# A change to a kernel

A Trainium2 kernel in Tile. Each change is traced through the code before it is run; then its result is given, and at the end why.

## The inputs

From the reference program:

~~~python
D_MODEL = 1024
BATCH = 1
SEQ = 512
DEPTH = 2
GRID_W = 64
CTX_LEN = 256
N_MIXERS = 2
N_MOD = 6
EPS = 1e-6
D_RNN = 1280
RG_BLOCKS = 10
RG_BLOCK_W = D_RNN // RG_BLOCKS
CONV_W = 4
CONV_PAD_L = 2
CONV_PAD_R = CONV_W - 1 - CONV_PAD_L
RG_C = 8.0
RG_A_MIN = 0.9
RG_A_MAX = 0.999
ML_HEADS = 8
ML_DQK = D_MODEL // (2 * ML_HEADS)
ML_DV = D_MODEL // ML_HEADS
ML_CHUNK = 64
ML_QK_W = ML_HEADS * ML_DQK
ML_V_W = ML_HEADS * ML_DV
ML_IN_W = 2 * ML_QK_W + ML_V_W + D_MODEL + 4 * ML_HEADS
ML_FGATE_BIAS_LO = 3.0
ML_FGATE_BIAS_HI = 6.0
N_GROUPS = 4
EXPERTS_PER_GROUP = 8
N_EXPERTS = N_GROUPS * EXPERTS_PER_GROUP
TOP_K = 2
D_EXPERT = 512
MOE_BLOCK = 128
kernel_name = 'bidir_rglru_mlstm_hier_moe_prefix_dit'
~~~

The reference program's inputs, by name, type and shape:

~~~text
x: float32 [1, 512, 1024]
c: float32 [1, 1024]
ctx: float32 [1, 256, 1024]
c_ctx: float32 [1024]
l0_ada_w: float32 [1024, 6144]
l0_ada_b: float32 [6144]
l0_norm1_g: float32 [1024]
l0_norm2_g: float32 [1024]
l0_rg_w_in: float32 [1024, 2560]
l0_rg_conv_w: float32 [4, 1280]
l0_rg_conv_b: float32 [1280]
l0_rg_w_a: float32 [2, 10, 128, 128]
l0_rg_b_a: float32 [2, 1280]
l0_rg_w_x: float32 [2, 10, 128, 128]
l0_rg_b_x: float32 [2, 1280]
l0_rg_lambda: float32 [2, 1280]
l0_rg_w_out: float32 [1280, 1024]
l0_moe_w_grp: float32 [1024, 4]
l0_moe_b_grp: float32 [4]
l0_moe_w_exp: float32 [1024, 32]
l0_moe_b_exp: float32 [32]
l0_moe_w_gate: float32 [32, 1024, 512]
l0_moe_w_up: float32 [32, 1024, 512]
l0_moe_w_down: float32 [32, 512, 1024]
l1_ada_w: float32 [1024, 6144]
l1_ada_b: float32 [6144]
l1_norm1_g: float32 [1024]
l1_norm2_g: float32 [1024]
l1_ml_w_in: float32 [1024, 3104]
l1_ml_b_gates: float32 [32]
l1_ml_norm_g: float32 [1024]
l1_ml_w_out: float32 [1024, 1024]
l1_moe_w_grp: float32 [1024, 4]
l1_moe_b_grp: float32 [4]
l1_moe_w_exp: float32 [1024, 32]
l1_moe_b_exp: float32 [32]
l1_moe_w_gate: float32 [32, 1024, 512]
l1_moe_w_up: float32 [32, 1024, 512]
l1_moe_w_down: float32 [32, 512, 1024]
final_norm_g: float32 [1024]
~~~

## The kernel

This version passes the check below. Parts that the changes do not touch are left out, as marked.

~~~python
from contextlib import ExitStack
import concourse.bass as bass
import concourse.tile as tile
from concourse import mybir
F32 = mybir.dt.float32
F32R = mybir.dt.float32r
BF = mybir.dt.bfloat16
I32 = mybir.dt.int32
AF = mybir.ActivationFunctionType
OP = mybir.AluOpType
AX = mybir.AxisListType
PSUM = bass.MemoryType.PSUM
ET = mybir.EngineType
P = 128
D = 1024
KD = D // P
SEQ = 512
CTX = 256
NTOK = SEQ + CTX
NT0 = NTOK // P
# ... lines 21 to 26 left out
NE = 32
NG = 4
EG = 8
F = 512
CAP = 64
NPAIR = NE // 2
BIG = 1.0e30
class Net:
    def __init__(self, tc, A, out):
        self.tc, self.nc, self.A, self.out = tc, tc.nc, A, out
        nc = self.nc
        self.mod = nc.dram_tensor("mod_rows", (2, 4, 2, D), F32, kind="Internal").ap()
        self.hd = [nc.dram_tensor(f"h2_rows{l}", ((NT0 if l == 0 else 4) * P + 1, D), F32, kind="Internal").ap()
                   for l in range(2)]
    def consts(self, ctx):
        tc, nc = self.tc, self.nc
        cp = ctx.enter_context(tc.tile_pool(name="consts", bufs=1))
        self.cp = cp
        jp = cp.tile([P, P], F32, name="jp")
        nc.gpsimd.iota(jp, pattern=[[1, P]], base=0, channel_multiplier=-1, allow_small_or_imprecise_dtypes=True)
        self.ident = cp.tile([P, P], F32, name="ident")
        nc.vector.tensor_scalar(self.ident, jp, 0.0, None, op0=OP.is_equal)
        self.identb = cp.tile([P, P], BF, name="identb")
        nc.vector.tensor_scalar(self.identb, jp, 0.0, None, op0=OP.is_equal)
        self.before = cp.tile([P, P], BF, name="before")
        nc.vector.tensor_scalar(self.before, jp, 0.0, None, op0=OP.is_gt)
        self.onesb = cp.tile([P, P], BF, name="onesb")
        nc.vector.memset(self.onesb, 1.0)
        self.sel = cp.tile([P, 2], F32, name="sel")
        nc.vector.tensor_reduce(self.sel, self.ident.rearrange("p (j i) -> p i j", i=32)[:, 0:2, :], AX.X, OP.add)
        self.esel = cp.tile([12, 12, 32], F32, name="esel")
        nc.vector.memset(self.esel, 0.0)
        nc.vector.tensor_copy(self.esel[:, :, 0:2], self.ident[0:12, 0:12].unsqueeze(2).to_broadcast([12, 12, 2]))
        self.cT = cp.tile([P, KD, 32], F32, name="cT")
        nc.vector.memset(self.cT, 0.0)
        self.modT = cp.tile([P, 2, 2, KD, 2], F32, name="modT")
# ... lines 63 to 70 stand in the diff
        self.ada_b = cp.tile([12, 2, 512], F32, name="ada_b")
    def ada_cond(self):
        tc, nc, A = self.tc, self.nc, self.A
        for l in range(2):
            nc.sync.dma_start(self.ada_b[:, l, :], A[f"l{l}_ada_b"].rearrange("(n f) -> n f", f=512))
        with tc.tile_pool(name="cond", bufs=1) as p, tc.tile_pool(name="condp", bufs=1, space=PSUM) as pp:
            cr = p.tile([16, P], F32, name="cr")
            nc.sync.dma_start(cr[0:8, :], A["c"].rearrange("b (k d) -> (b k) d", d=P))
            nc.sync.dma_start(cr[8:16, :], A["c_ctx"].rearrange("(k d) -> k d", d=P))
            cs = p.tile([16, P], F32, name="cs")
            nc.scalar.activation(cs, cr, AF.Silu)
            pt = pp.tile([P, 16], F32, name="pt")
            nc.tensor.transpose(pt, cs, self.ident[0:16, 0:16])
            nc.vector.tensor_copy(self.cT[:, :, 0:2], pt.rearrange("p (i k) -> p k i", i=2))
    def ada_load(self, l, n, pool, tag="ws"):
        w = pool.tile([P, KD, 256], F32, name=tag)
        self.nc.sync.dma_start(w, self.A[f"l{l}_ada_w"][:, n * 256:(n + 1) * 256].rearrange("(k p) f -> p k f", p=P))
        return w
    def ada_mm(self, l, n, w, psum, work):
        nc, A = self.nc, self.A
        v, q = divmod(n, 4)
        ps = psum.tile([P, 512], F32, name="pg")
# ... lines 93 to 99 left out
        nc.scalar.activation(part, ps[:, 0:256], AF.Copy)
        ps2 = psum.tile([P, 512], F32, name="pg")
        if v < 2:
# ... lines 103 to 108 left out
            else:
                g = self.g1T[l][:, 2 * q:2 * q + 2].unsqueeze(2).to_broadcast([P, 2, 2])
                nc.vector.scalar_tensor_tensor(o, src, 1.0, g, op0=OP.add, op1=OP.mult)
        else:
            nc.tensor.matmul(ps2[0:2, 0:256], self.sel, part, start=True, stop=True)
            row = work.tile([2, 256], F32, name="mrow", bufs=1)
            if v == 4:
                g2 = work.tile([2, 256], F32, name="g2row", bufs=1)
                g = A[f"l{l}_norm2_g"]
                nc.sync.dma_start(g2, bass.AP(tensor=g.tensor, offset=g.offset + q * 256, ap=[[0, 2], [1, 256]]))
                nc.vector.scalar_tensor_tensor(row, ps2[0:2, 0:256], 1.0, g2, op0=OP.add, op1=OP.mult)
# ... lines 120 to 122 left out
    def mod_bcast(self, t, l, v, i):
        src = self.mod[l, v, i]
        self.nc.sync.dma_start(t, bass.AP(tensor=src.tensor, offset=src.offset, ap=[[0, P], [1, D]]))
    def rstd(self, ss, n, width):
        nc = self.nc
        nc.vector.tensor_scalar(ss[:, 0:n], ss[:, 0:n], 1.0 / width, EPS, op0=OP.mult, op1=OP.add)
        nc.scalar.activation(ss[:, 0:n], ss[:, 0:n], AF.Sqrt)
        nc.vector.reciprocal(ss[:, 0:n], ss[:, 0:n])
    def norm_T(self, l, xt, hhi, hlo, lat_perm, psum, work):
        nc = self.nc
        ss = work.tile([P, NT0], F32, name="ss")
        xn = work.tile([P, NT0, D], F32, name="xn")
        for t in range(NT0):
            nc.scalar.activation(xn[:, t, :], xt[:, t, :], AF.Square, accum_out=ss[:, t:t + 1])
        self.rstd(ss, NT0, D)
        for t in range(NT0):
            nc.vector.tensor_scalar(xn[:, t, :], xt[:, t, :], ss[:, t:t + 1], None, op0=OP.mult)
        for k in range(KD):
            pt = psum.tile([P, 2, 512], F32, name="pa")
# ... lines 142 to 158 left out
    def rg_small(self, l=0):
        tc, nc, A = self.tc, self.nc, self.A
        cp = self.cp
        svT = cp.tile([P, 126], F32, name="svT")
        self.g1T = [svT[:, 0:8], svT[:, 118:126]]
        with tc.tile_pool(name="sv", bufs=1) as p, tc.tile_pool(name="svp", bufs=1, space=PSUM) as pp:
# ... lines 165 to 172 left out
            pt = pp.tile([P, 126], F32, name="ptsv")
# ... lines 174 to 198 left out
    def rg_mixer(self, ctx_y):
        tc, nc, A = self.tc, self.nc, self.A
        self.y = ctx_y.tile([P, NB, NTOK], F32, name="yrg")
        with ExitStack() as st:
            hp = st.enter_context(tc.tile_pool(name="h0", bufs=1))
            wsp = st.enter_context(tc.tile_pool(name="ws", bufs=3))
            hhi = hp.tile([P, KD, NTOK], F32R, name="hhi")
            hlo = hp.tile([P, KD, NTOK], F32R, name="hlo")
            pa = st.enter_context(tc.tile_pool(name="pa", bufs=2, space=PSUM))
            pb = st.enter_context(tc.tile_pool(name="pb", bufs=2, space=PSUM))
            with tc.tile_pool(name="n0", bufs=1) as wk:
# ... lines 210 to 213 left out
                nxt = self.ada_load(0, 0, wsp), self.ada_load(0, 1, wsp)
                for n in range(8):
                    w, nxt = nxt[0], nxt[1:]
                    if n + 2 < 8:
                        nxt = nxt + (self.ada_load(0, n + 2, wsp),)
# ... lines 219 to 221 left out
            with tc.tile_pool(name="m0", bufs=2) as wk, tc.tile_pool(name="m1", bufs=1) as w1:
# ... lines 223 to 226 left out
                def proj(wt, c):
                    hi = wk.tile([P, KD, P], F32R, name="whi")
                    lo = wk.tile([P, KD, P], F32R, name="wlo")
# ... lines 230 to 238 left out
                def stage_a(s, w):
                    for c in range(2):
                        b = 2 * s + c
                        ps = proj(w, c)
                        up = wk.tile([P, 773], F32, name="up")
# ... lines 244 to 257 left out
                def stage_b(s, wg):
                    q4, a4, i4 = [], [], []
                    for c in range(2):
                        b = 2 * s + c
                        u = uc[b]
                        def gate(m):
                            ps = pb.tile([P, 1024], F32, name="pg")
# ... lines 265 to 267 left out
                        for d in range(2):
                            v = d * NB + b
                            ps = gate(2 * d)
                            tr = wk.tile([P, NTOK], F32, name="tr")
# ... lines 272 to 332 left out
    def rg_out(self, x):
# ... lines 334 to 336 left out
        with tc.tile_pool(name="ro", bufs=1) as w1, tc.tile_pool(name="ro2", bufs=2) as wk, \
                tc.tile_pool(name="rop", bufs=4, space=PSUM) as pp:
# ... lines 339 to 342 left out
            gt = w1.tile([P, 2, D], F32, name="gt1")
# ... lines 344 to 356 left out
    def moe_prep(self, l, x, NT, rt):
        tc, nc, A = self.tc, self.nc, self.A
        off = NT0 - NT
        hd = self.hd[l]
        lg = rt.tile([P, NT, 36], F32, name="lg")
        with ExitStack() as st:
            w1 = st.enter_context(tc.tile_pool(name="mp1", bufs=1))
            wk = st.enter_context(tc.tile_pool(name="mp2", bufs=2))
            pp = st.enter_context(tc.tile_pool(name="mpp", bufs=2, space=PSUM))
# ... lines 366 to 381 left out
            for t in range(NT):
# ... lines 383 to 391 left out
                hT = wk.tile([P, KD, P], F32, name="h2T")
                for a in range(2):
                    pt = pp.tile([P, 4, P], F32, name="pt")
# ... lines 395 to 415 left out
            nc.gpsimd.iota(pos, pattern=[[1, NE]], base=0, channel_multiplier=0,
                           allow_small_or_imprecise_dtypes=True)
# ... lines 418 to 436 left out
            o2 = w1.tile([P, NT, NE], F32, name="o2")
            first(e1, NE, o2, m2, "b")
            V.tensor_sub(m2, m2, m1)
            nc.scalar.activation(m2, m2, AF.Exp)
            V.tensor_scalar(m1, m2, 1.0, None, op0=OP.add)
# ... lines 442 to 444 left out
            wt = w1.tile([P, NT, NE], F32, name="wt")
            V.tensor_mul(wt, o1, bc(m1, NE))
            V.tensor_mul(e1, o2, bc(m2, NE))
            V.tensor_add(wt, wt, e1)
            asg = w1.tile([P, NT, NE], BF, name="asg")
            V.tensor_add(asg, o1, o2)
            cum = w1.tile([P, NT, NE], BF, name="cum")
# ... lines 452 to 454 left out
            tot = w1.tile([P, NE], BF, name="tot")
            V.tensor_add(tot, cum[:, NT - 1, :], asg[:, NT - 1, :])
            pr = pp.tile([P, NT, NE], F32, name="pt")
            nc.tensor.matmul(pr, self.before, asg, start=True, stop=False)
            nc.tensor.matmul(pr, self.onesb, cum, start=False, stop=True)
            pc = pp.tile([P, NE], F32, name="pl")
            nc.tensor.matmul(pc, self.onesb, tot, start=True, stop=True)
            self.cnt = rt.tile([1, NE + NPAIR], I32, name="cnt")
            V.tensor_copy(self.cnt[:, 0:NE], pc[0:1, :])
            V.tensor_reduce(self.cnt[:, NE:], pc[0:1, :].rearrange("p (a b) -> p a b", b=2), AX.X, OP.max)
            self.rk = rt.tile([P, NE, NT], F32, name="rk")
            rkv = self.rk.rearrange("p e t -> p t e")
            V.scalar_tensor_tensor(rkv, pr, 1.0, asg, op0=OP.add, op1=OP.mult)
            V.tensor_scalar(self.rk, self.rk, -1.0, None, op0=OP.add)
            self.tb = rt.tile([P, NT, 2], BF, name="tb")
            for t in range(NT):
                nc.gpsimd.memset(self.tb[:, t, 0:1], float(P * t))
            V.tensor_scalar(self.tb[:, :, 1:2], self.pidx.unsqueeze(1).to_broadcast([P, NT, 1]), 1.0, None, op0=OP.add)
            self.wp = rt.tile([P, NT, NE, 3], BF, name="wp")
            for j in range(3):
                V.tensor_copy(self.wp[:, :, :, j], wt)
                if j < 2:
                    V.tensor_sub(wt, wt, self.wp[:, :, :, j])
    def moe(self, l, x, NT, wring, nring):
        tc, nc, A = self.tc, self.nc, self.A
        off = NT0 - NT
        hd = self.hd[l]
        V = nc.vector
        with ExitStack() as st:
            rt = st.enter_context(tc.tile_pool(name="rt", bufs=1))
            pieces = {}
            def piece(name, e, h):
                w = wring.tile([P, 4, F], F32, name="wring")
                if name == "down":
                    w = w.rearrange("p a b -> p (a b)").rearrange("p (j d) -> p j d", j=2)
                    src = A[f"l{l}_moe_w_down"][e, h * 256:(h + 1) * 256, :].rearrange("(p j) d -> p j d", j=2)
                else:
                    src = A[f"l{l}_moe_w_{name}"][e, h * 512:(h + 1) * 512, :].rearrange("(p j) f -> p j f", j=4)
                nc.sync.dma_start(w, src)
                pieces[name, e, h] = w
            order = []
            for p in range(NPAIR):
                for h in range(2):
                    for n in ("gate", "up"):
                        for i in range(2):
                            order.append((n, 2 * p + i, h))
                for h in range(2):
                    for i in range(2):
                        order.append(("down", 2 * p + i, h))
            self.moe_prep(l, x, NT, rt)
# ... lines 505 to 511 stand in the diff
            gt = w1.tile([P, len(conds), D], F32, name="gt2b")
# ... lines 513 to 591 stand in the diff
                    for n, ps in (("gate", pg), ("up", pu)):
                        for j in range(4):
                            for i in range(2):
# ... lines 595 to 720 stand in the diff
        tc, nc, A = self.tc, self.nc, self.A
        V = nc.vector
        W = A["l1_ml_w_in"]
        self.qT = sp.tile([P, 4, SEQ], F32, name="qT")
        self.kT = sp.tile([P, 4, SEQ], F32, name="kT")
        self.kt = sp.tile([P, NT0, 512], F32, name="kt")
        self.v1 = sp.tile([P, NT0, 8, 129], F32, name="v1")
        self.og = sp.tile([P, 4, D], F32, name="og")
        self.li = sp.tile([64, NTOK], F32, name="li")
        self.lf = sp.tile([64, NTOK], F32, name="lf")
        nc.gpsimd.memset(self.v1[:, :, :, 128:129], 1.0)
        with ExitStack() as st:
            hp = st.enter_context(tc.tile_pool(name="h1", bufs=1))
            wsp = st.enter_context(tc.tile_pool(name="ws1", bufs=2))
            hhi = hp.tile([P, KD, NTOK], F32R, name="hhi")
            hlo = hp.tile([P, KD, NTOK], F32R, name="hlo")
            pa = st.enter_context(tc.tile_pool(name="pa1", bufs=2, space=PSUM))
            pb = st.enter_context(tc.tile_pool(name="pb1", bufs=2, space=PSUM))
            with tc.tile_pool(name="n1", bufs=1) as wk:
                self.norm_T(1, x, hhi, hlo, True, pa, wk)
            with tc.tile_pool(name="i1", bufs=2) as wk, tc.tile_pool(name="i2", bufs=1) as w1:
                ng = w1.tile([P, D], F32, name="ng")
                g = A["l1_ml_norm_g"]
                nc.sync.dma_start(ng, bass.AP(tensor=g.tensor, offset=g.offset, ap=[[0, P], [1, D]]))
                def load(c0, n):
                    w = wsp.tile([P, KD, n], F32, name="ws")
                    nc.sync.dma_start(w, W[:, c0:c0 + n].rearrange("(k p) f -> p k f", p=P))
                    return w
                def split(w, n=256):
                    parts = []
                    for a in range(2):
                        hi = wk.tile([P, 4, n], F32R, name="whi", bufs=3)
                        lo = wk.tile([P, 4, n], F32R, name="wlo", bufs=3)
                        self.split(hi, lo, w[:, 4 * a:4 * a + 4, :], nc.gpsimd)
                        parts.append((hi, lo))
                    return parts
                def chan(ps, parts, c, t0, t1):
                    for k in range(KD):
                        hi, lo = parts[k // 4]
                        for j, (w, h) in enumerate(((hi, hhi), (hi, hlo), (lo, hhi))):
                            nc.tensor.matmul(ps, w[:, k % 4, c * P:(c + 1) * P], h[:, k, t0:t1],
                                             start=k == 0 and j == 0, stop=k == KD - 1 and j == 2)
                def toks(ps, parts, t):
                    for k in range(KD):
                        hi, lo = parts[k // 4]
                        for j, (w, h) in enumerate(((hi, hhi), (hi, hlo), (lo, hhi))):
                            nc.tensor.matmul(ps, h[:, k, t * P:(t + 1) * P], w[:, k % 4, :],
                                             start=k == 0 and j == 0, stop=k == KD - 1 and j == 2)
                wg0 = w1.tile([P, KD, 32], F32, name="wg0")
# ... lines 770 to 775 left out
                wgp = wsp.tile([P, KD, 4, 32], F32, name="ws")
# ... lines 777 to 780 left out
                chan(ps[:, 1, :], parts, 0, CTX, NTOK)
                chan(ps[:, 0, 256:512], parts, 0, 0, CTX)
# ... lines 783 to 819 left out
    def ml_att(self, st, yT):
        tc, nc = self.tc, self.nc
        V = nc.vector
        w1 = st.enter_context(tc.tile_pool(name="at1", bufs=1))
# ... lines 824 to 826 left out
        ppw = st.enter_context(tc.tile_pool(name="atw", bufs=2, space=PSUM))
# ... lines 828 to 833 left out
        V.tensor_scalar(ab, ab, 1.0, None, op0=OP.add)
        nc.scalar.activation(ab, ab, AF.Ln)
        V.scalar_tensor_tensor(lf, lf, 0.0, ab, op0=OP.min, op1=OP.subtract)
# ... lines 837 to 841 left out
        for d, (a, z) in enumerate(dirs):
            sg = 1 if d == 0 else -1
# ... lines 844 to 869 left out
        for src, dst, o, n in ((wst, sT, 0, NT0), (r, rT, CTX, 4), (emn, eT, 0, 4)):
            pt = ppw.tile([P, 512], F32, name="pw")
# ... lines 872 to 874 left out
        for t in range(4):
            pt = ppw.tile([P, 512], F32, name="pw")
# ... lines 877 to 893 left out
        wk = st.enter_context(tc.tile_pool(name="at2", bufs=2))
        C = w1.tile([P, 2, 4, 4, 129], F32, name="C")
        for d in range(2):
            seq = [(0, 1)] + ([(2,), (3,), (4,)] if d == 0 else [(5,), (4,), (3,)])
            for i, ts in enumerate(seq):
# ... lines 899 to 912 left out
                for b in range(4):
# ... lines 914 to 916 left out
                    else:
                        cp = cn - 1 if d == 0 else cn + 1
# ... lines 919 to 922 left out
        nc.gpsimd.iota(jp, pattern=[[1, P]], base=0, channel_multiplier=-1, allow_small_or_imprecise_dtypes=True)
# ... lines 924 to 926 left out
        for h in range(8):
            b, q0 = h // 2, 64 * (h % 2)
            ps = pps.tile([P, 512], F32, name="ps")
# ... lines 930 to 932 left out
            pd = []
# ... lines 934 to 945 left out
            for cp in range(2):
# ... lines 947 to 959 left out
                for j in range(2):
                    c = 2 * cp + j
                    V.tensor_scalar(hs[:, c, h, :], po[:, j, 0:128], den[:, j, 0:1], None, op0=OP.mult)
                    V.scalar_tensor_tensor(hs[:, c, h, :], po[:, j, 129:257], den[:, j, 1:2], hs[:, c, h, :],
                                           op0=OP.mult, op1=OP.add)
        for c in range(4):
# ... lines 966 to 968 left out
            V.tensor_reduce(ss, sq, AX.X, OP.add)
            self.rstd(ss, 8, P)
            V.tensor_mul(sq, hs[:, c], ss.unsqueeze(2).to_broadcast([P, 8, P]))
            V.tensor_mul(sq.rearrange("p h e -> p (h e)"), sq.rearrange("p h e -> p (h e)"), self.og[:, c, :])
            for a in range(2):
                pt = ppw.tile([P, 4, P], F32, name="pw")
                for k in range(4):
                    nc.tensor.transpose(pt[:, k, :], sq[:, 4 * a + k, :], self.ident)
                for k in range(4):
                    dst = yT[:, 4 * a + k, :].rearrange("p (r w) -> p r w", w=GRID_W)[:, :, 16 * c:16 * c + 16]
                    nc.scalar.activation(dst, pt[:, k, :].rearrange("p (w r) -> p r w", r=ROWS), AF.Copy)
    def ml_out(self, x, yT):
        tc, nc, A = self.tc, self.nc, self.A
        with tc.tile_pool(name="mo", bufs=1) as w1, tc.tile_pool(name="mo2", bufs=2) as wk, \
                tc.tile_pool(name="mop", bufs=4, space=PSUM) as pp:
            wo = w1.tile([P, KD, D], F32, name="wo1")
# ... lines 985 to 987 left out
            gt = w1.tile([P, D], F32, name="gt11")
            self.mod_bcast(gt, 1, 0, 0)
            for t in range(4):
                for h in range(2):
                    ps = pp.tile([P, 512], F32, name="po1")
                    for k in range(KD):
                        nc.tensor.matmul(ps, yT[:, k, t * P:(t + 1) * P], wo[:, k, h * 512:(h + 1) * 512],
                                         start=k == 0, stop=k == KD - 1)
                    tmp = wk.tile([P, 512], F32, name="tmp1")
                    nc.vector.tensor_mul(tmp, ps, gt[:, h * 512:(h + 1) * 512])
                    xs = x[:, 2 + t, h * 512:(h + 1) * 512]
                    nc.vector.tensor_add(xs, xs, tmp)
    def final(self, x):
        tc, nc, A = self.tc, self.nc, self.A
        with tc.tile_pool(name="fin", bufs=2) as wk, tc.tile_pool(name="fin1", bufs=1) as w1:
            fg = w1.tile([P, D], F32, name="fg")
            g = A["final_norm_g"]
            nc.sync.dma_start(fg, bass.AP(tensor=g.tensor, offset=g.offset, ap=[[0, P], [1, D]]))
            for t in range(4):
                xs = x[:, 2 + t, :]
                y = wk.tile([P, D], F32, name="yf")
                ss = wk.tile([P, 1], F32, name="ssf")
                nc.scalar.activation(y, xs, AF.Square, accum_out=ss)
                self.rstd(ss, 1, D)
                nc.vector.scalar_tensor_tensor(y, xs, ss, fg, op0=OP.mult, op1=OP.mult)
                nc.sync.dma_start(self.out[0, t * P:(t + 1) * P, :], y)
def body(tc, A, out, upto=None, dbg=None):
    nc = tc.nc
    with ExitStack() as ctx:
        n = Net(tc, A, out)
        n.consts(ctx)
        n.ada_cond()
        n.rg_small()
        ypool = tc.tile_pool(name="ypool", bufs=1, side="right")
        yp = ypool.__enter__()
        n.rg_mixer(yp)
        xp = ctx.enter_context(tc.tile_pool(name="xp", bufs=1))
        x = xp.tile([P, NT0, D], F32, name="xres")
        n.rg_out(x)
        ypool.__exit__(None, None, None)
# ... lines 1028 to 1035 stand in the diff
        lat = lambda a: a.rearrange("(t p) d -> p t d", p=P)
        sp = tc.tile_pool(name="store", bufs=1, side="right")
        store = sp.__enter__()
        n.ml_in(x, store)
        with tc.tile_pool(name="yTp", bufs=1) as yTp:
            yT = yTp.tile([P, KD, SEQ], F32, name="yT")
            with ExitStack() as st:
                n.ml_att(st, yT)
            n.ml_out(x, yT)
        sp.__exit__(None, None, None)
        if upto == "ml":
            nc.sync.dma_start(lat(dbg["x"]), x[:, 2:6, :])
            return
        with tc.tile_pool(name="wring2", bufs=14) as wring:
            n.moe(1, x, 4, wring, 14)
# ... lines 1051 to 1059 left out
_INS.append("final_norm_g")
def kernel(**inputs):
# ... lines 1062 to 1070 left out
    out = nc.dram_tensor("out_0_dram", (1, SEQ, D), F32, kind="ExternalOutput").ap()
# ... lines 1072 to 1075 left out
~~~

## The check

Each version is built for the chip and then run in the instruction-level simulator with its race detector on. The run must end, and the outputs must be finite and agree with the reference within bounds. A version can fail by a data race, a semaphore race, a deadlock, NaN or inf, wrong values, a read of memory that it has not written, or a refusal by the build. The simulator fills memory that was never written with NaN and refuses most reads of bytes that still belong to an earlier tile. Tile gives a tile its slot at its first write; tiles of one tag take their slots in the order in which the code first writes them, while other ready work may be reordered; a deadlock over slots is found when the kernel is built. The race detector takes semaphore waits and drains, with what follows from them, as order. Queue order serves between TensorE's matmuls and transposes, except in the row-tile case below; on another engine it does not order a compute instruction's write after an earlier compute instruction's read, whatever the distance. It also counts as data races, when nothing orders them, two engines on one PSUM bank and 32-partition quadrant, reads included; two matmuls from different row tiles of one tiling mode into one bank and quadrant; and two Pool instructions in which different Q7 cores both read or both write the same 16 partitions, the cores being counted from each operand's start partition. A wait on an engine's compute instruction covers its earlier compute instructions. Most reads of SBUF or PSUM bytes last written under another tensor's name are refused, padding included.

## Change 1, to the kernel above

~~~diff
--- before.py
+++ after.py
@@ -63,8 +63,11 @@
         self.iota64 = cp.tile([P, P], F32, name="iota64")
         nc.gpsimd.iota(self.iota64.rearrange("p (a b) -> p a b", a=2), pattern=[[0, 2], [1, 64]], base=0,
                        channel_multiplier=0, allow_small_or_imprecise_dtypes=True)
-        self.iotat = cp.tile([P, NTOK], F32, name="iotat")
-        nc.gpsimd.iota(self.iotat, pattern=[[1, NTOK]], base=1, channel_multiplier=0,
+        self.iota1 = cp.tile([P, P], F32, name="iota1")
+        nc.gpsimd.iota(self.iota1, pattern=[[1, P]], base=1, channel_multiplier=0,
+                       allow_small_or_imprecise_dtypes=True)
+        self.tile0 = cp.tile([P, NT0], F32, name="tile0")
+        nc.gpsimd.iota(self.tile0, pattern=[[P, NT0]], base=0, channel_multiplier=0,
                        allow_small_or_imprecise_dtypes=True)
         self.pidx = cp.tile([P, 1], F32, name="pidx")
         nc.gpsimd.iota(self.pidx, pattern=[[0, 1]], base=0, channel_multiplier=1, allow_small_or_imprecise_dtypes=True)
@@ -505,7 +508,7 @@
             wk = st.enter_context(tc.tile_pool(name="mw", bufs=2))
             w1 = st.enter_context(tc.tile_pool(name="mw1", bufs=1))
             pgu = st.enter_context(tc.tile_pool(name="pgu", bufs=1, space=PSUM))
-            pdn = st.enter_context(tc.tile_pool(name="pdn", bufs=1, space=PSUM))
+            pdn = st.enter_context(tc.tile_pool(name="pdn", bufs=2, space=PSUM))
             ptr = st.enter_context(tc.tile_pool(name="ptr", bufs=2, space=PSUM))
             psc = st.enter_context(tc.tile_pool(name="psc", bufs=2, space=PSUM))
             conds = (0, 1) if l == 0 else (0,)
@@ -513,79 +516,67 @@
             for i in conds:
                 self.mod_bcast(gt[:, i, :], l, 3, i)
             st.enter_context(tc.manual_schedule(engines={ET.PE, ET.DVE, ET.Activation, ET.Pool}))
-            def table(e0, ne, off):
-                M = 2 * CAP
+            def table(p, off):
                 oh = wk.tile([P, NT, 2, CAP], BF, name="oh")
-                rk = self.rk[:, e0:e0 + ne, :]
+                rk = self.rk[:, 2 * p:2 * p + 2, :]
                 if off is not None:
-                    r2 = wk.tile([P, 1, NT], F32, name="rkoff")
+                    r2 = w1.tile([P, 2, NT], F32, name="rkoff")
                     V.tensor_scalar(r2, rk, off, None, op0=OP.subtract)
                     rk = r2
-                rk = rk.rearrange("p e t -> p t e").unsqueeze(3).to_broadcast([P, NT, ne, CAP])
-                io = self.iota64[:, 0:CAP].unsqueeze(1).unsqueeze(1).to_broadcast([P, NT, ne, CAP])
-                for i in range(0, 2, ne):
-                    V.tensor_tensor(oh[:, :, i:i + ne, :], io, rk, OP.is_equal)
-                def mm():
-                    ps = ptr.tile([P, 8], F32, name="tr")
-                    for c in range(1 + ne):
-                        o = ps[:, 0:2] if c == 0 else ps[:, 3 * c - 1:3 * c + 2]
-                        for t in range(NT):
-                            rhs = self.tb[:, t, :] if c == 0 else self.wp[:, t, e0 + c - 1, :]
-                            nc.tensor.matmul(o, oh[:, t].rearrange("p a b -> p (a b)"), rhs,
-                                             start=t == 0, stop=t == NT - 1)
-                    s = wk.tile([P, 8], F32, name="slot")
-                    n = 2 + 3 * ne
-                    nc.scalar.activation(s[:, 0:n], ps[:, 0:n], AF.Copy)
-                    r = wk.tile([P, 4], F32, name="slotr", bufs=8)
-                    V.tensor_add(r[:, 0:1], s[:, 0:1], s[:, 1:2])
-                    idx = wk.tile([P, 1], I32, name="idx", bufs=3)
-                    V.tensor_copy(idx, r[:, 0:1])
-                    for lo, hi, c in (((0, P, 2),) if ne == 1 else ((0, CAP, 2), (CAP, P, 5))):
-                        V.tensor_add(s[lo:hi, 0:1], s[lo:hi, c:c + 1], s[lo:hi, c + 1:c + 2])
-                        V.tensor_add(r[lo:hi, 1:2], s[lo:hi, 0:1], s[lo:hi, c + 2:c + 3])
-                    if l == 0:
-                        V.tensor_scalar(r[:, 2:3], r[:, 0:1], CTX + 0.5, r[:, 1:2], op0=OP.is_lt, op1=OP.mult)
-                        V.tensor_sub(r[:, 1:2], r[:, 1:2], r[:, 2:3])
-                    return idx, r
-                return mm
-            def onehot(r):
-                oht = w1.tile([P, NT * P], F32R, name="oht")
-                V.tensor_scalar(oht, self.iotat[:, 0:NT * P], r[:, 0:1], None, op0=OP.is_equal)
-                return oht
-            def gather(idx, n):
-                xg = w1.tile([P, D], F32, name="xg")
-                nc.gpsimd.indirect_dma_start(out=xg[0:n, :], out_offset=None, in_=hd,
-                                             in_offset=bass.IndirectOffsetOnAxis(ap=idx[0:n, 0:1], axis=0))
-                return xg
-            def tokens_T(xg, n, xT=None):
-                if xT is None:
-                    xT = w1.tile([P, KD, P], F32, name="xT")
+                V.tensor_tensor(oh, self.iota64[:, 0:CAP].unsqueeze(1).unsqueeze(1).to_broadcast([P, NT, 2, CAP]),
+                                rk.rearrange("p e t -> p t e").unsqueeze(3).to_broadcast([P, NT, 2, CAP]), OP.is_equal)
+                return oh
+            def slots(p, oh, r, idx):
+                ps = ptr.tile([P, 8], F32, name="tr")
+                for c in range(3):
+                    o = ps[:, 0:2] if c == 0 else ps[:, 3 * c - 1:3 * c + 2]
+                    for t in range(NT):
+                        rhs = self.tb[:, t, :] if c == 0 else self.wp[:, t, 2 * p + c - 1, :]
+                        nc.tensor.matmul(o, oh[:, t].rearrange("p a b -> p (a b)"), rhs,
+                                         start=t == 0, stop=t == NT - 1)
+                s = w1.tile([P, 8], F32, name="slot")
+                nc.scalar.activation(s, ps, AF.Copy)
+                V.tensor_add(r[:, 0:1], s[:, 0:1], s[:, 1:2])
+                V.tensor_copy(idx, r[:, 0:1])
+                for lo, hi, c in ((0, CAP, 2), (CAP, P, 5)):
+                    V.tensor_add(s[lo:hi, 0:1], s[lo:hi, c:c + 1], s[lo:hi, c + 1:c + 2])
+                    V.tensor_add(r[lo:hi, 1:2], s[lo:hi, 0:1], s[lo:hi, c + 2:c + 3])
+                if l == 0:
+                    V.tensor_scalar(r[:, 2:3], r[:, 0:1], CTX + 0.5, r[:, 1:2], op0=OP.is_lt, op1=OP.mult)
+                    V.tensor_sub(r[:, 1:2], r[:, 1:2], r[:, 2:3])
+            def onehot(oht, r):
+                rt_ = w1.tile([P, NT], F32, name="rt_")
+                V.tensor_scalar(rt_, self.tile0[:, 0:NT], r, -1.0, op0=OP.subtract, op1=OP.mult)
+                V.tensor_tensor(oht.rearrange("p (t n) -> p t n", n=P),
+                                self.iota1.unsqueeze(1).to_broadcast([P, NT, P]),
+                                rt_.unsqueeze(2).to_broadcast([P, NT, P]), OP.is_equal)
+            def gather(idx, xg):
+                nc.gpsimd.indirect_dma_start(out=xg, out_offset=None, in_=hd,
+                                             in_offset=bass.IndirectOffsetOnAxis(ap=idx[:, 0:1], axis=0))
+            def tokens_T(xg, xT):
                 for h in range(2):
                     pt = ptr.tile([P, 4, P], F32, name="tr")
                     for j in range(4):
-                        nc.tensor.transpose(pt[:, j, 0:n], xg[0:n, h * 512 + j:h * 512 + 512:4], self.ident[0:n, 0:n])
-                    nc.scalar.activation(xT[:, 4 * h:4 * h + 4, 0:n], pt[:, :, 0:n], AF.Copy)
-                return xT
+                        nc.tensor.transpose(pt[:, j, :], xg[:, h * 512 + j:h * 512 + 512:4], self.ident)
+                    nc.scalar.activation(xT[:, 4 * h:4 * h + 4, :], pt, AF.Copy)
             def scatter_tile(t, h, lhsT, ys):
                 ps = psc.tile([P, 512], F32, name="ps")
                 for i, y in enumerate(ys):
                     nc.tensor.matmul(ps, lhsT, y, start=i == 0, stop=i == len(ys) - 1)
                 xs = x[:, off + t, h * 512:(h + 1) * 512]
                 V.tensor_add(xs, xs, ps)
-            def weigh(yh, yl, ps, r, cols):
-                for ph, (a, z), c in cols:
-                    y = w1.tile([P, 512], F32, name="yw")[a:z]
-                    V.scalar_tensor_tensor(y, ps[a:z, ph, :], r[a:z, 1:2], gt[a:z, 0, c * 512:(c + 1) * 512],
-                                           op0=OP.mult, op1=OP.mult)
-                    if l == 0:
-                        y2 = w1.tile([P, 512], F32, name="yw2")[a:z]
-                        V.scalar_tensor_tensor(y2, ps[a:z, ph, :], r[a:z, 2:3], gt[a:z, 1, c * 512:(c + 1) * 512],
-                                               op0=OP.mult, op1=OP.mult)
-                        V.tensor_add(y, y, y2)
-                    nc.scalar.activation(yh[a:z, ph, :], y, AF.Copy)
-                    V.tensor_sub(yl[a:z, ph, :], y, yh[a:z, ph, :].bitcast(F32))
+            def weigh(yh, yl, ps, r, g, k=slice(0, P)):
+                y = w1.tile([P, 512], F32, name="yw")[k]
+                V.scalar_tensor_tensor(y, ps, r[:, 1:2], g[:, 0, :], op0=OP.mult, op1=OP.mult)
+                if l == 0:
+                    y2 = w1.tile([P, 512], F32, name="yw2")[k]
+                    V.scalar_tensor_tensor(y2, ps, r[:, 2:3], g[:, 1, :], op0=OP.mult, op1=OP.mult)
+                    V.tensor_add(y, y, y2)
+                nc.scalar.activation(yh, y, AF.Copy)
+                nc.gpsimd.tensor_sub(yl, y, yh.bitcast(F32))
             def gate_up(p, xT, fill):
                 e = (2 * p, 2 * p + 1)
+                step = 0
                 pg = pgu.tile([P, F], F32, name="pg")
                 pu = pgu.tile([P, F], F32, name="pu")
                 for h in range(2):
@@ -595,126 +586,165 @@
                                 nc.tensor.matmul(ps[64 * i:64 * i + 64, :], xT[:, 4 * h + j, 64 * i:64 * i + 64],
                                                  pieces[n, e[i], h][:, j, :], start=h == 0 and j == 0,
                                                  stop=h == 1 and j == 3)
-                            if fill:
-                                fill.pop(0)()
-                s = wk.tile([P, F], F32, name="sg")
+                            for f in fill.pop(step, ()):
+                                f()
+                            step += 1
+                s = w1.tile([P, F], F32, name="sg")
                 nc.scalar.activation(s, pg, AF.Silu)
                 V.tensor_mul(s, s, pu)
                 return s
-            def down(p, s, r, between):
-                e = (2 * p, 2 * p + 1)
-                oht = onehot(r)
+            def hidden_T(s):
                 hT = w1.tile([P, 4, P], F32, name="hT")
                 pt = ptr.tile([P, 4, P], F32, name="tr")
                 for h in range(2):
                     for j in range(2):
                         nc.tensor.transpose(pt[:, 2 * h + j, :], s[:, 256 * h + j:256 * h + 256:2], self.ident)
                     nc.scalar.activation(hT[:, 2 * h:2 * h + 2, :], pt[:, 2 * h:2 * h + 2, :], AF.Copy)
-                between()
-                pd = pdn.tile([P, 2, 512], F32, name="pd")
-                yh = w1.tile([P, 2, 512], F32R, name="yh")
-                yl = w1.tile([P, 2, 512], F32R, name="yl")
-                for c in range(2):
-                    for h in range(2):
-                        for j in range(2):
-                            for i in range(2):
-                                nc.tensor.matmul(pd[64 * i:64 * i + 64, c, :], hT[:, 2 * h + j, 64 * i:64 * i + 64],
-                                                 pieces["down", e[i], h][:, j, c * 512:(c + 1) * 512],
-                                                 start=h == 0 and j == 0, stop=h == 1 and j == 1)
-                    weigh(yh, yl, pd, r, ((c, (0, P), c),))
-                todo = []
-                for t in range(NT):
-                    for c in range(2):
-                        todo.append(lambda t=t, c=c: scatter_tile(t, c, oht[:, t * P:(t + 1) * P],
-                                                                  (yh[:, c, :], yl[:, c, :])))
-                return todo
-            hm = [w1.tile([P, 2, P], F32, name=f"hm{i}") for i in range(2)]
-            rm = [w1.tile([P, 4], F32, name=f"rm{i}") for i in range(2)]
-            sm = w1.tile([P, 256], F32, name="sm")
-            def more_up(e, off):
-                idx, r = table(e, 1, off)()
-                nw = 3 if l == 0 else 2
-                V.tensor_copy(rm[e % 2][:, 0:nw], r[:, 0:nw])
-                xg = gather(idx, CAP)
-                xT = w1.tile([P, KD, CAP], F32, name="xT2")
-                tokens_T(xg, CAP, xT)
-                pg = pgu.tile([P, F], F32, name="pg")
-                pu = pgu.tile([P, F], F32, name="pu")
-                for h in range(2):
-                    for n, ps in (("gate", pg), ("up", pu)):
-                        for j in range(4):
-                            for i in range(2):
-                                nc.tensor.matmul(ps[64 * i:64 * i + 64, 0:256], xT[:, 4 * h + j, 0:CAP],
-                                                 pieces[n, e, h][:, j, 256 * i:256 * i + 256],
-                                                 start=h == 0 and j == 0, stop=h == 1 and j == 3)
-                s = sm
-                nc.scalar.activation(s[:, 0:256], pg[:, 0:256], AF.Silu)
-                V.tensor_mul(s[:, 0:256], s[:, 0:256], pu[:, 0:256])
-                pt = ptr.tile([P, 4, P], F32, name="tr")
-                for j in range(2):
-                    nc.tensor.transpose(pt[:, j, :], s[:, j:256:2], self.ident)
-                nc.scalar.activation(hm[e % 2], pt[:, 0:2, :], AF.Copy)
-            def more_down(e):
-                hT, r = hm[e % 2], rm[e % 2]
-                oht = w1.tile([P, NT * P], F32R, name="oht2")
-                V.tensor_scalar(oht, self.iotat[:, 0:NT * P], r[:, 0:1], None, op0=OP.is_equal)
-                pd = pdn.tile([P, 2, 512], F32, name="pd")
+                return hT
+            def down(p, hT, c, yh, yl, r):
+                pd = pdn.tile([P, 512], F32, name="pd")
                 for h in range(2):
                     for j in range(2):
                         for i in range(2):
-                            nc.tensor.matmul(pd[64 * i:64 * i + 64, 0, :], hT[:, j, 64 * h:64 * h + 64],
-                                             pieces["down", e, h][:, j, i * 512:(i + 1) * 512],
+                            nc.tensor.matmul(pd[64 * i:64 * i + 64, :], hT[:, 2 * h + j, 64 * i:64 * i + 64],
+                                             pieces["down", 2 * p + i, h][:, j, c * 512:(c + 1) * 512],
                                              start=h == 0 and j == 0, stop=h == 1 and j == 1)
-                yh = w1.tile([P, 1, 512], F32R, name="yh2")
-                yl = w1.tile([P, 1, 512], F32R, name="yl2")
-                weigh(yh, yl, pd, r, ((0, (0, CAP), 0), (0, (CAP, P), 1)))
+                weigh(yh[:, c, :], yl[:, c, :], pd, r, gt[:, :, c * 512:(c + 1) * 512])
+            dup = w1.tile([P, 2, 2, CAP], F32, name="dup")
+            for c in range(2):
+                V.tensor_copy(dup[:, :, c, :], self.ident.rearrange("p (i s) -> p i s", i=2))
+            xgm = w1.tile([P, D], F32, name="xgm")
+            xTm = w1.tile([P, KD, P], F32, name="xTm")
+            sm = w1.tile([P, 2, 256], F32, name="sm")
+            hm = w1.tile([P, 2, 2, P], F32, name="hm")
+            rd = w1.tile([P, 2, 4], F32, name="rd")
+            rm = [w1.tile([P, 4], F32, name=f"rm{j}") for j in range(2)]
+            rl = w1.tile([P, 4], F32, name="rl")
+            idm = w1.tile([P, 1], I32, name="idm")
+            idl = w1.tile([P, 1], I32, name="idl")
+            yh2 = w1.tile([P, 2, 512], F32R, name="yh2")
+            yl2 = w1.tile([P, 2, 512], F32R, name="yl2")
+            nw = 3 if l == 0 else 2
+            def more_up(p, i, r):
+                ps = psc.tile([P, 512], F32, name="ps")
+                nc.tensor.matmul(ps[:, 0:nw], dup[:, i].rearrange("p a b -> p (a b)"), r[:, 0:nw], start=True, stop=True)
+                V.tensor_copy(rd[:, i, 0:nw], ps[:, 0:nw])
+                ps = psc.tile([P, 512], F32, name="ps")
+                for c, n in enumerate(("gate", "up")):
+                    for h in range(2):
+                        for j in range(4):
+                            for a in range(2):
+                                nc.tensor.matmul(ps[64 * a:64 * a + 64, 256 * c:256 * c + 256],
+                                                 xTm[:, 4 * h + j, 64 * i:64 * i + 64],
+                                                 pieces[n, 2 * p + i, h][:, j, 256 * a:256 * a + 256],
+                                                 start=h == 0 and j == 0, stop=h == 1 and j == 3)
+                nc.scalar.activation(sm[:, i, :], ps[:, 0:256], AF.Silu)
+                V.tensor_mul(sm[:, i, :], sm[:, i, :], ps[:, 256:512])
+            def more_down(p, i):
+                pt = ptr.tile([P, 4, P], F32, name="tr")
+                for j in range(2):
+                    nc.tensor.transpose(pt[:, j, :], sm[:, i, j:256:2], self.ident)
+                nc.scalar.activation(hm[:, i], pt[:, 0:2, :], AF.Copy)
+                pd = pdn.tile([P, 512], F32, name="pd")
+                for h in range(2):
+                    for j in range(2):
+                        for a in range(2):
+                            nc.tensor.matmul(pd[64 * a:64 * a + 64, :], hm[:, i, j, 64 * h:64 * h + 64],
+                                             pieces["down", 2 * p + i, h][:, j, a * 512:(a + 1) * 512],
+                                             start=h == 0 and j == 0, stop=h == 1 and j == 1)
+                for c in range(2):
+                    k = slice(64 * c, 64 * c + 64)
+                    weigh(yh2[k, i, :], yl2[k, i, :], pd[k], rd[k, i, :], gt[k, :, c * 512:(c + 1) * 512], k)
+            def more_scatter(i):
+                oht = w1.tile([P, NT * P], F32R, name="oht2")
+                onehot(oht, rd[:, i, 0:1])
                 for t in range(NT):
                     for c in range(2):
                         k = slice(64 * c, 64 * c + 64)
-                        scatter_tile(t, c, oht[k, t * P:(t + 1) * P], (yh[k, 0, :], yl[k, 0, :]))
+                        scatter_tile(t, c, oht[k, t * P:(t + 1) * P], (yh2[k, i, :], yl2[k, i, :]))
+            def more_prep(p, r, idx, off, xg):
+                slots(p, table(p, off), r, idx)
+                gather(idx, xg)
             roff = w1.tile([P, 1], F32, name="roff")
-            tabs, xgs = {}, {}
+            rr, xgs = {}, {}
             order = order[::-1]
             def load(n):
                 for _ in range(n):
                     if order:
                         piece(*order.pop())
+            def cnt(p):
+                return nc.values_load(self.cnt[0:1, NE + p:NE + p + 1], min_val=0, max_val=NT * P)
+            def each(p, f, *a):
+                for i in range(2):
+                    n = nc.values_load(self.cnt[0:1, 2 * p + i:2 * p + i + 1], min_val=0, max_val=NT * P)
+                    with tc.If(n > CAP):
+                        f(p, i, *a) if f is not more_scatter else f(i)
+            def prepare(p):
+                rr[p] = wk.tile([P, 4], F32, name="slotr", bufs=4)
+                idx = wk.tile([P, 1], I32, name="idx")
+                oh = table(p, None)
+                def step():
+                    slots(p, oh, rr[p], idx)
+                    xgs[p] = w1.tile([P, D], F32, name="xg")
+                    gather(idx, xgs[p])
+                return step
+            def further(p, m):
+                with tc.If(m > CAP):
+                    more_prep(p, rm[p % 2], idm, float(CAP), xgm)
             load(nring)
-            tabs[0] = table(0, 2, None)()
-            xgs[0] = gather(tabs[0][0], P)
-            tabs[1] = table(2, 2, None)()
-            xT = tokens_T(xgs[0], P)
-            xgs[1] = gather(tabs[1][0], P)
+            prepare(0)()
+            xT = w1.tile([P, KD, P], F32, name="xT")
+            tokens_T(xgs[0], xT)
+            prepare(1)()
+            m = cnt(0)
+            further(0, m)
+            nxt = prepare(2)
             todo = []
             for p in range(NPAIR):
-                s = gate_up(p, xT, todo)
+                fill = {}
+                if nxt:
+                    fill[0] = [nxt]
+                for i, f in enumerate(todo):
+                    fill.setdefault(16 - len(todo) + i, []).append(f)
+                s = gate_up(p, xT, fill)
                 if p + 1 < NPAIR:
-                    xT = tokens_T(xgs[p + 1], P)
-                m = nc.values_load(self.cnt[0:1, NE + p:NE + p + 1], min_val=0, max_val=NT * P)
+                    xT = w1.tile([P, KD, P], F32, name="xT")
+                    tokens_T(xgs[p + 1], xT)
                 with tc.If(m > CAP):
-                    for e in (2 * p, 2 * p + 1):
-                        n = nc.values_load(self.cnt[0:1, e:e + 1], min_val=0, max_val=NT * P)
-                        with tc.If(n > CAP):
-                            with tc.If(n > 2 * CAP):
-                                V.memset(roff, 2.0 * CAP)
-                                with tc.For_i(2 * CAP, n, CAP):
-                                    more_up(e, roff)
-                                    more_down(e)
-                                    V.tensor_scalar(roff, roff, float(CAP), None, op0=OP.add)
-                            more_up(e, float(CAP))
+                    with tc.If(m > 2 * CAP):
+                        V.memset(roff, 2.0 * CAP)
+                        with tc.For_i(2 * CAP, m, CAP) as o:
+                            xg = w1.tile([P, D], F32, name="xg")
+                            more_prep(p, rl, idl, roff, xg)
+                            tokens_T(xg, xTm)
+                            for i in range(2):
+                                more_up(p, i, rl)
+                                more_down(p, i)
+                                more_scatter(i)
+                            V.tensor_scalar(roff, roff, float(CAP), None, op0=OP.add)
+                    tokens_T(xgm, xTm)
+                    each(p, more_up, rm[p % 2])
                 load(8)
-                nxt = table(2 * p + 4, 2, None) if p + 2 < NPAIR else None
-                def between():
-                    if nxt:
-                        tabs[p + 2] = nxt()
-                        xgs[p + 2] = gather(tabs[p + 2][0], P)
-                todo = down(p, s, tabs[p][1], between)
-                with tc.If(m > CAP):
-                    for e in (2 * p, 2 * p + 1):
-                        n = nc.values_load(self.cnt[0:1, e:e + 1], min_val=0, max_val=NT * P)
-                        with tc.If(n > CAP):
-                            more_down(e)
+                hT = hidden_T(s)
+                oht = w1.tile([P, NT * P], F32R, name="oht")
+                onehot(oht, rr[p][:, 0:1])
+                nxt = prepare(p + 3) if p + 3 < NPAIR else None
+                m0 = m
+                if p + 1 < NPAIR:
+                    m = cnt(p + 1)
+                    further(p + 1, m)
+                with tc.If(m0 > CAP):
+                    each(p, more_down)
+                yh = w1.tile([P, 2, 512], F32R, name="yh")
+                yl = w1.tile([P, 2, 512], F32R, name="yl")
+                down(p, hT, 0, yh, yl, rr[p])
+                with tc.If(m0 > CAP):
+                    each(p, more_scatter)
+                down(p, hT, 1, yh, yl, rr[p])
                 load(4)
+                todo = [lambda t=t, c=c, oht=oht, yh=yh, yl=yl: scatter_tile(t, c, oht[:, t * P:(t + 1) * P],
+                                                                             (yh[:, c, :], yl[:, c, :]))
+                        for c in range(2) for t in range(NT)]
             for f in todo:
                 f()
     def ml_in(self, x, sp):
@@ -1028,8 +1058,8 @@
         if upto == "rg":
             nc.sync.dma_start(dbg["x"].rearrange("(t p) d -> p t d", p=P), x)
             return
-        with tc.tile_pool(name="wring", bufs=14) as wring:
-            n.moe(0, x, NT0, wring, 14)
+        with tc.tile_pool(name="wring", bufs=13) as wring:
+            n.moe(0, x, NT0, wring, 13)
         if upto == "moe0":
             nc.sync.dma_start(dbg["x"].rearrange("(t p) d -> p t d", p=P), x)
             return
~~~

### Trace

1. The hunks, in order:
   - consts: `iotat` [P,768] becomes `iota1` [P,128] and `tile0` [P,6].
   - moe pools: `pdn` goes to bufs=2, with one-bank tiles.
   - helpers: `table` now only builds `oh`; `slots`, `onehot`, `gather`, `tokens_T` and `weigh` take their destinations, and `weigh` moves one subtraction to Pool.
   - `gate_up`: `fill` is now a dictionary keyed by step 0..15.
   - further rounds: new tiles `dup`, `xgm`, `xTm`, `sm`, `hm`, `rd`, `rm`, `rl`, `idm`, `idl`, `yh2`, `yl2`; the steps split into `more_up`, `more_down`, `more_scatter` and `more_prep`.
   - main loop: `prepare(p)` gathers earlier, inside `gate_up`. The overflow loop allocates its own `xg`.
   - layer 0 ring: 14 slots become 13, in both the pool and `nring`.

2. Constants. Token rows carry `128*t + p + 1`. `rt_ = (tile0 - r) * -1 = r - 128t`, and `iota1` holds 1..128. For r=1 the match is t=0, n=0; for r=300, t=2 gives 44 and n=43; for r=768, t=5 gives 128 and n=127. An empty slot has r=0, so `rt_` is 0, -128, ..., and never matches. The one-hot values are right, and both iotas are written before use.

3. PSUM. `pg` and `pu` take two banks, `pd` 2x2 KiB takes two, `tr` two and `ps` two: eight in all, so they fit. This sum also needs `name=` to act as the tag: in `ptr`, the tiles named "tr" are bound to `ps` in `slots` and to `pt` in `tokens_T`, and keying by variable would exceed eight banks.

4. Could gate and up in one bank of `more_up` clear each other? The gate group over columns 0:256 finishes all h, j and a before c=1 starts. The up group's start then clears bits, not data, as the Trainium skill's PSUM page states. The halves a=0 and a=1 occupy different quadrants. It closes: no gate matmul follows.

5. `dup`. `dup[q,i,c,s] = ident[q,64i+s]`, so the matmul sends r[64i+s] to output row 64c+s. `r[:, 0:nw]` is written by `slots`: columns 0 and 1 always, column 2 when l==0, and nw is 3 only then. Every operand column is written.

6. `weigh` on Pool. `nc.gpsimd.tensor_sub(yl, y, yh.bitcast(F32))` has all three operands in SBUF, since the PSUM tile is read only by the Vector instructions. GpSimd cannot touch PSUM by the Trainium skill's PSUM page, and this use does not. For `k` the operands all start at 0 or 64. Legal.

7. Space. Main growth in w1: `dup` 1 KiB, `xgm` 4, `xTm` 4, `sm` 1 more, and `yh2`/`yl2` 4 more together. Removed: `xT2` 2 KiB, one `sg` buffer 2, and part of `iotat` about 2.5; layer 0 also gives back an 8 KiB ring slot. Layer 1 has a shorter `oht` and one `gt` row. The total cannot be formed from the printed lines, but the net growth is small.

8. Slots of `xg`, tag in w1, so bufs=1. The writes before the loop: `prepare(0)()` makes `xgs[0]`, then `tokens_T(xgs[0], xT)` reads it. `prepare(1)()` makes `xgs[1]`. Then `nxt = prepare(2)` writes only `oh`.

9. Iteration p=0. `fill[0] = [nxt]`, so `gate_up` at step 0 runs `slots(2)`, then `xgs[p] = w1.tile(... name="xg")` and its gather for p=2. This write stands in the code before `tokens_T(xgs[1], xT)`. Can it get the slot? The gather waits on Pool for the transposes of `xgs[1]`. Those transposes follow the remaining matmuls of `gate_up(0)` on TensorE, which need ring pieces and earlier results but not `xgs[2]`. No conditional block lies between. This wait ends, so it costs time only, and `xgs[2]` then owns the sole slot.

10. Still in p=0, after `tokens_T(xgs[1])`: under `tc.If(m > CAP)` and `tc.If(m > 2 * CAP)`, the `For_i` body has `xg = w1.tile([P, D], F32, name="xg")`, first written by `gather(idl, xg)` in `more_prep`. Who holds the one slot? `xgs[2]` does. Its only reader is `tokens_T(xgs[2], xT)`, in iteration p=1 after `gate_up(1)`. Does any line free it sooner? None does: `xgs[2]` is not copied elsewhere, and `xgm` is a separate tile.

11. The cycle follows. The loop's gather needs the slot of `xgs[2]`. That slot is released after the transposes of iteration 1. Those transposes stand behind the If block in the order of TensorE, which `manual_schedule` covers, and an If is scheduled as one discrete unit that later instructions cannot enter. The block cannot be placed until the gather inside it has a slot. The count at run time does not matter, because the block is built whether or not `m > 128`.

12. Did the earlier version have this overlap? There `xgs[p+2]` was gathered in `between()`, after the conditional block, and `xgs[p+1]` had already been transposed before it. The loop's `xg` lived and died with the slot free. Moving the gather to step 0 of `gate_up(p)` is what puts a live tile across the block.

13. A middle trip, p=7: `xgs[9]` is gathered in `gate_up(7)`, the loop's `xg` follows, and `xgs[9]` is read in iteration 8. The same cycle. At p=14 and p=15 `nxt` is None, since `prepare(p + 3)` stops at pair 15, so nothing is live across the block there. The first trip already blocks.

14. The other tags. `slotr` has bufs=4; with `rr[p]`, `rr[p+1]` and `rr[p+2]` live, `rr[p+3]` is first written in the next `gate_up`, which fits. `oh` has bufs=2: `prepare(p+3)` leaves one live while `further(p+1)` writes the second inside its If and consumes it there. `xT` has one slot, and the new one follows the last read by `gate_up(p)`. These hold.

15. `yh2`, `hm` and `rd` in the overflow loop are used up before `each(p, more_up, ...)` rewrites them, so values would be right if the build got that far.

16. Weighing: the arithmetic and bank use hold up, and no race was found. The single-slot `xg` shared by `xgs[p+2]` and the overflow loop forms a cycle on every schedule. The forecast is a deadlock over slots, found when the kernel is built.

Verdict before the run: it deadlocks (chance of passing: 4 in 100).

### Result

The version deadlocked.

~~~text
DeadlockException: Deadlock detected!
Tile wring_3843 (needed by I-3844, InstDMACopy from kernel.py::496) is waiting for a slot of tag 'wring' (without tag= or offset=, a tile's tag is its name) of pool 'wring' (bufs=13); all of that tag's slots are held by wring_3175, wring_3177, wring_3179, wring_3181, wring_3183, wring_3185, wring_3187, wring_3189, wring_3191, wring_3193, wring_3195, wring_3197, wring_3199.
Tile xg_3441 (needed by I-3426, BassTileConditionalBlock from kernel.py::713) is waiting for a slot of tag 'xg' (without tag= or offset=, a tile's tag is its name) of pool 'mw1' (bufs=1); all of that tag's slots are held by xg_3376.
If the tiles on a line above must be live at the same time, raise bufs= for their tag or give some of them another tag.
  line 1102, in kernel: with tile.TileContext(nc) as tc:
~~~

## Trying a fix

Steps 10 and 11 found this fault: `xg_3441` is the overflow loop's tile, wanted by block I-3426, and `xg_3376` is `xgs[2]`, holding tag `xg`'s only slot. `wring_3843` waits behind that block. The loop needs a buffer outside that tag; `xgm`, refilled through `idm`, costs no space.

~~~diff
--- before.py
+++ after.py
@@ -715,7 +715,6 @@
                         V.memset(roff, 2.0 * CAP)
                         with tc.For_i(2 * CAP, m, CAP) as o:
-                            xg = w1.tile([P, D], F32, name="xg")
-                            more_prep(p, rl, idl, roff, xg)
-                            tokens_T(xg, xTm)
+                            more_prep(p, rl, idl, roff, xgm)
+                            tokens_T(xgm, xTm)
                             for i in range(2):
                                 more_up(p, i, rl)
@@ -723,4 +722,5 @@
                                 more_scatter(i)
                             V.tensor_scalar(roff, roff, float(CAP), None, op0=OP.add)
+                        gather(idm, xgm)
                     tokens_T(xgm, xTm)
                     each(p, more_up, rm[p % 2])
~~~

The conditional block no longer asks for a slot of `xg`, so `xgs[p + 2]` may stay live across it. The loop overwrites `xgm`, but `idm` still holds the indices from `further`, and the new gather restores the rows before `tokens_T(xgm, xTm)`. SBUF use does not grow. What remains is a fault that the deadlock hid, such as a race in the conditional rounds; a pass is likelier than not. Chance of passing: 75 in 100.

The patched version passed the check.

The run confirms that taking the loop's tile off tag `xg` ends the deadlock; the patched version was not run on a chip. The patch cures the fault for the check. It gives up a buffer of the loop's own and gathers the `idm` rows twice where `m > 2 * CAP`; whether the run took that branch is not printed. That `xg_3376` "is `xgs[2]`" is inferred from the code. As to the deadlock alone, the loop need not leave the tag: the message offers a second buffer for tag `xg` as well as another tag for the loop's tile. Either takes 4 KiB more per partition.

## Why change 1 failed

A conditional block is placed as one unit, whatever the count is at run time. Every slot that its body needs must therefore be obtainable without an instruction that can only be placed after it. The message gives the other half of the rule: without `tag=`, a tile's tag is its name, so both gathers drew on one slot. In the passing kernel `between()` gathered after the block, and `xgs[p + 1]` was transposed before it, so the slot was free.

On a chip. The build stops while the instructions are being ordered, so no program exists and nothing reaches a chip.

The trace in hindsight. Steps 10 and 11 decided it, with step 9 showing why the wait of `xgs[2]` on `xgs[1]` ends by itself, and step 12 naming what protected the earlier order. Step 1 errs in calling `sm`, `hm`, `rm`, `yh2` and `yl2` new, since the earlier version already had tiles of these names (`hm` as `hm0` and `hm1`, `rm` as `rm0` and `rm1`), and the change reshapes all but `rm`. Step 15 errs in a detail: `more_up` rewrites `rd` and `sm`, while `hm` and `yh2` are rewritten by `more_down`, which `each(p, more_down)` calls after the block. The message settles step 3's condition that a tile's name serves as its tag. The trace did not foresee the accompanying `wring` line. Step 7 formed no total; the patched version, which allocates no further tile, passes, so the space suffices for the check. The values and races of steps 15 and 16 could not be run on the failing version; the patched version's run reported no fault in them. No second fault showed.

To carry over. When the first write of a tile is moved ahead of a conditional block or loop, check whether the tile is still to be read after the block, and whether its tag then has slots left for the tiles that the block's body allocates.
